# Filler matmuls on TensorE at the first stalls of the mixer phase, written to a column range of one PSUM bank

A Trainium2 kernel in raw Bass, reviewed for correctness before it was run.

## The reference

~~~python
import math
import jax, jax.numpy as jnp
from jax import lax
import numpy as np
D_MODEL = 1024
BATCH = 1
SEQ = 1024
DEPTH = 1
HEAD_DIM = 64
GDN_HEADS = 6
GDN_DIM = GDN_HEADS * HEAD_DIM
GDN_CONV = 4
GDN_CHUNK = 64
NSA_HEADS = 6
NSA_KV_HEADS = 2
NSA_GROUP = NSA_HEADS // NSA_KV_HEADS
NSA_DIM = NSA_HEADS * HEAD_DIM
NSA_KV_DIM = NSA_KV_HEADS * HEAD_DIM
CMP_STRIDE = 16
CMP_LEN = 2 * CMP_STRIDE
SEL_BLOCK = 64
SEL_TOPK = 8
WINDOW = 512
Q_BLOCK = 128
CONV_CH = 256
CONV_WIDTH = 31
MIX_DIM = GDN_DIM + NSA_DIM + CONV_CH
D_FF = 2816
FFN_CONV = 3
ROPE_THETA = 10000.0
EPS = 1e-6
NEG = -1e30
FORCE = 1e4
SPLIT_SIZES = (GDN_DIM, GDN_DIM, GDN_DIM, GDN_DIM, GDN_HEADS, GDN_HEADS,
               NSA_DIM, NSA_KV_DIM, NSA_KV_DIM, NSA_KV_DIM, NSA_KV_DIM, NSA_KV_DIM, NSA_KV_DIM,
               3 * NSA_HEADS, 2 * CONV_CH)
IN_DIM = sum(SPLIT_SIZES)
kernel_name = "hybrid_gdn_nsa_conformer_block"
def rms_norm(x, g):
    xf = x.astype(jnp.float32)
    y = xf * lax.rsqrt(jnp.mean(xf * xf, axis=-1, keepdims=True) + EPS)
    return (y * g.astype(jnp.float32)).astype(x.dtype)
def causal_dwconv(x, w):
    k = w.shape[0]
    xp = jnp.pad(x, ((0, 0), (k - 1, 0), (0, 0)))
    return lax.conv_general_dilated(xp, w[:, None, :].astype(x.dtype), window_strides=(1,), padding='VALID',
                                    dimension_numbers=('NWC', 'WIO', 'NWC'), feature_group_count=x.shape[-1])
def rope_tables(positions):
    inv = 1.0 / (ROPE_THETA ** (jnp.arange(0, HEAD_DIM, 2, dtype=jnp.float32) / HEAD_DIM))
    ang = positions.astype(jnp.float32)[..., None] * inv
    return jnp.cos(ang), jnp.sin(ang)
def apply_rope(x, cos, sin):
    x1, x2 = jnp.split(x.astype(jnp.float32), 2, axis=-1)
    c = cos[:, :, None]
    s = sin[:, :, None]
    return jnp.concatenate([x1 * c - x2 * s, x1 * s + x2 * c], axis=-1).astype(x.dtype)
def masked_softmax(s, valid):
    s = jnp.where(valid, s.astype(jnp.float32), NEG)
    return jnp.where(valid, jax.nn.softmax(s, axis=-1), 0.0)
def gated_deltanet(q, k, v, z, a, b, conv_w, a_log, dt_bias, norm_g):
    bsz, seq, _ = q.shape
    f32 = jnp.float32
    qkv = jax.nn.silu(causal_dwconv(jnp.concatenate([q, k, v], axis=-1), conv_w))
    q, k, v = jnp.split(qkv, 3, axis=-1)
    heads = lambda t: t.reshape(bsz, seq, GDN_HEADS, HEAD_DIM).transpose(0, 2, 1, 3).astype(f32)
    q, k, v = heads(q), heads(k), heads(v)
    q = q * lax.rsqrt(jnp.sum(q * q, -1, keepdims=True) + EPS) * (HEAD_DIM ** -0.5)
    k = k * lax.rsqrt(jnp.sum(k * k, -1, keepdims=True) + EPS)
    beta = jax.nn.sigmoid(b.astype(f32)).transpose(0, 2, 1)
    g = (-jnp.exp(a_log.astype(f32))[:, None]
         * jax.nn.softplus(a.astype(f32) + dt_bias.astype(f32)).transpose(0, 2, 1))
    n_chunks = seq // GDN_CHUNK
    ch = lambda t: t.reshape(bsz, GDN_HEADS, n_chunks, GDN_CHUNK, *t.shape[3:])
    q, k, v, beta, g = ch(q), ch(k), ch(v), ch(beta), ch(g)
    g = jnp.cumsum(g, axis=-1)
    tri = jnp.tril(jnp.ones((GDN_CHUNK, GDN_CHUNK), bool))
    tri_strict = jnp.tril(jnp.ones((GDN_CHUNK, GDN_CHUNK), bool), -1)
    decay = jnp.exp(jnp.where(tri, g[..., :, None] - g[..., None, :], -jnp.inf))
    kk = jnp.einsum('bhnid,bhnjd->bhnij', k, k)
    lower = jnp.where(tri_strict, beta[..., :, None] * kk * decay, 0.0)
    rhs = jnp.concatenate([v * beta[..., None], k * (beta * jnp.exp(g))[..., None]], axis=-1)
    sol = lax.linalg.triangular_solve(jnp.eye(GDN_CHUNK, dtype=f32) + lower, rhs,
                                      left_side=True, lower=True, unit_diagonal=True)
    u, w = jnp.split(sol, 2, axis=-1)
    qk = jnp.einsum('bhnid,bhnjd->bhnij', q, k) * decay
    def step(state, inp):
        q_c, k_c, u_c, w_c, g_c, qk_c = inp
        v_new = u_c - jnp.einsum('bhcd,bhde->bhce', w_c, state)
        o = (jnp.einsum('bhcd,bhde->bhce', q_c * jnp.exp(g_c)[..., None], state)
             + jnp.einsum('bhij,bhje->bhie', qk_c, v_new))
        g_last = g_c[..., -1:]
        state = (state * jnp.exp(g_last)[..., None]
                 + jnp.einsum('bhcd,bhce->bhde', k_c * jnp.exp(g_last - g_c)[..., None], v_new))
        return state, o
    xs = tuple(jnp.moveaxis(t, 2, 0) for t in (q, k, u, w, g, qk))
    state0 = jnp.zeros((bsz, GDN_HEADS, HEAD_DIM, HEAD_DIM), f32)
    _, o = lax.scan(step, state0, xs)
    o = o.transpose(1, 0, 3, 2, 4).reshape(bsz, seq, GDN_HEADS, HEAD_DIM)
    o = rms_norm(o, norm_g) * jax.nn.silu(z.astype(f32).reshape(bsz, seq, GDN_HEADS, HEAD_DIM))
    return o.reshape(bsz, seq, GDN_DIM).astype(z.dtype)
def compress(t, w, pe):
    bsz, seq, h, d = t.shape
    c = t.reshape(bsz, seq // CMP_STRIDE, CMP_STRIDE, h, d)
    blk = jnp.concatenate([c[:, :-1], c[:, 1:]], axis=2) + pe[:, None, :].astype(t.dtype)
    return jnp.einsum('bnlhd,lde->bnhe', blk, w.astype(t.dtype))
def native_sparse_attention(q, k_cmp, v_cmp, k_sel, v_sel, k_win, v_win, gate_logits, cos, sin,
                            w_ck, w_cv, pe_ck, pe_cv):
    bsz, seq, _ = q.shape
    dt = q.dtype
    nqb = seq // Q_BLOCK
    n_cmp = seq // CMP_STRIDE - 1
    n_slc = seq // SEL_BLOCK
    topk = min(SEL_TOPK, n_slc)
    scale = HEAD_DIM ** -0.5
    perm = (1, 0, 3, 4, 2, 5)
    q = apply_rope(q.reshape(bsz, seq, NSA_HEADS, HEAD_DIM), cos, sin)
    q = q.reshape(bsz, nqb, Q_BLOCK, NSA_KV_HEADS, NSA_GROUP, HEAD_DIM).transpose(perm)
    gates = jax.nn.sigmoid(gate_logits).reshape(bsz, nqb, Q_BLOCK, NSA_KV_HEADS, NSA_GROUP, 3).transpose(perm)
    kvh = lambda t: t.reshape(bsz, seq, NSA_KV_HEADS, HEAD_DIM)
    cmp_end = np.arange(n_cmp) * CMP_STRIDE + CMP_LEN - 1
    kc = apply_rope(compress(kvh(k_cmp), w_ck, pe_ck), cos[:, cmp_end], sin[:, cmp_end]).transpose(0, 2, 1, 3)
    vc = compress(kvh(v_cmp), w_cv, pe_cv).transpose(0, 2, 1, 3)
    ks = apply_rope(kvh(k_sel), cos, sin).transpose(0, 2, 1, 3).reshape(bsz, NSA_KV_HEADS, n_slc, SEL_BLOCK, HEAD_DIM)
    vs = kvh(v_sel).transpose(0, 2, 1, 3).reshape(bsz, NSA_KV_HEADS, n_slc, SEL_BLOCK, HEAD_DIM)
    pad = ((0, 0), (0, 0), (WINDOW, 0), (0, 0))
    kw = jnp.pad(apply_rope(kvh(k_win), cos, sin).transpose(0, 2, 1, 3), pad)
    vw = jnp.pad(kvh(v_win).transpose(0, 2, 1, 3), pad)
    cmp_end_j = jnp.asarray(cmp_end)
    ci = np.arange(n_cmp)[:, None] * CMP_STRIDE
    sj = np.arange(n_slc)[None, :] * SEL_BLOCK
    overlap = jnp.asarray(((ci < sj + SEL_BLOCK) & (ci + CMP_LEN > sj)).astype(np.float32))
    slc = jnp.arange(n_slc)
    bi = jnp.arange(bsz)[:, None, None, None]
    hi = jnp.arange(NSA_KV_HEADS)[None, :, None, None]
    span = WINDOW + Q_BLOCK
    def block(inp):
        qi, q_b, g_b = inp
        t = qi * Q_BLOCK + jnp.arange(Q_BLOCK)
        s = jnp.einsum('bhgqd,bhnd->bhgqn', q_b, kc) * scale
        p_c = masked_softmax(s, cmp_end_j[None, :] <= t[:, None])
        o_c = jnp.einsum('bhgqn,bhnd->bhgqd', p_c.astype(dt), vc)
        imp = jnp.einsum('bhgqn,nj->bhqj', p_c, overlap)
        cur = t // SEL_BLOCK
        forced = (slc[None, :] == 0) | (slc[None, :] == cur[:, None]) | (slc[None, :] == cur[:, None] - 1)
        imp = jnp.where(forced, FORCE, jnp.where(slc[None, :] * SEL_BLOCK <= t[:, None], imp, -1.0))
        _, idx = lax.top_k(imp, topk)
        k_g = ks[bi, hi, idx].reshape(bsz, NSA_KV_HEADS, Q_BLOCK, topk * SEL_BLOCK, HEAD_DIM)
        v_g = vs[bi, hi, idx].reshape(bsz, NSA_KV_HEADS, Q_BLOCK, topk * SEL_BLOCK, HEAD_DIM)
        kpos = (idx[..., None] * SEL_BLOCK + jnp.arange(SEL_BLOCK)).reshape(bsz, NSA_KV_HEADS, Q_BLOCK, -1)
        s = jnp.einsum('bhgqd,bhqkd->bhgqk', q_b, k_g) * scale
        p_s = masked_softmax(s, kpos[:, :, None] <= t[:, None])
        o_s = jnp.einsum('bhgqk,bhqkd->bhgqd', p_s.astype(dt), v_g)
        k_b = lax.dynamic_slice_in_dim(kw, qi * Q_BLOCK, span, axis=2)
        v_b = lax.dynamic_slice_in_dim(vw, qi * Q_BLOCK, span, axis=2)
        wpos = qi * Q_BLOCK - WINDOW + jnp.arange(span)
        diff = t[:, None] - wpos[None, :]
        s = jnp.einsum('bhgqd,bhkd->bhgqk', q_b, k_b) * scale
        p_w = masked_softmax(s, (diff >= 0) & (diff < WINDOW) & (wpos[None, :] >= 0))
        o_w = jnp.einsum('bhgqk,bhkd->bhgqd', p_w.astype(dt), v_b)
        return g_b[..., 0:1] * o_c + g_b[..., 1:2] * o_s + g_b[..., 2:3] * o_w
    out = lax.map(block, (jnp.arange(nqb), q, gates))
    return out.transpose(1, 0, 4, 2, 3, 5).reshape(bsz, seq, NSA_DIM)
def conformer_conv(u, dw_w, dw_b, ln_g, ln_b):
    a, gt = jnp.split(u, 2, axis=-1)
    h = causal_dwconv(a * jax.nn.sigmoid(gt), dw_w) + dw_b.astype(u.dtype)
    hf = h.astype(jnp.float32)
    mu = jnp.mean(hf, -1, keepdims=True)
    var = jnp.mean(jnp.square(hf - mu), -1, keepdims=True)
    hf = (hf - mu) * lax.rsqrt(var + EPS) * ln_g.astype(jnp.float32) + ln_b.astype(jnp.float32)
    return jax.nn.silu(hf).astype(u.dtype)
def conv_gated_mlp(x, w_up, conv_w, w_down):
    h = causal_dwconv(x @ w_up, conv_w)
    gt, val = jnp.split(h, 2, axis=-1)
    return (jax.nn.silu(gt) * val) @ w_down
def setup_inputs(seed: int = 0) -> dict:
    key = jax.random.key(seed)
    ks = jax.random.split(key, 26)
    f32 = jnp.float32
    nrm = lambda k, shape, sc: jax.random.normal(k, shape, f32) * sc
    gain = lambda k, n: 1.0 + 0.05 * jax.random.normal(k, (DEPTH, n), f32)
    dt = jnp.exp(jax.random.uniform(ks[10], (DEPTH, GDN_HEADS), f32, math.log(1e-3), math.log(1e-1)))
    return {
        "x": jax.random.normal(ks[0], (BATCH, SEQ, D_MODEL), f32),
        "positions": (jnp.arange(SEQ, dtype=jnp.int32)[None, :]
                      + jax.random.randint(ks[1], (BATCH, 1), 0, SEQ, dtype=jnp.int32)),
        "norm_mix_pre": gain(ks[2], D_MODEL),
        "norm_mix_post": gain(ks[3], D_MODEL),
        "norm_ffn_pre": gain(ks[4], D_MODEL),
        "norm_ffn_post": gain(ks[5], D_MODEL),
        "w_in": nrm(ks[6], (DEPTH, D_MODEL, IN_DIM), D_MODEL ** -0.5),
        "w_out": nrm(ks[7], (DEPTH, MIX_DIM, D_MODEL), MIX_DIM ** -0.5),
        "gdn_conv_w": nrm(ks[8], (DEPTH, GDN_CONV, 3 * GDN_DIM), GDN_CONV ** -0.5),
        "gdn_a_log": jnp.log(jax.random.uniform(ks[9], (DEPTH, GDN_HEADS), f32, 1.0, 16.0)),
        "gdn_dt_bias": dt + jnp.log(-jnp.expm1(-dt)),
        "gdn_norm_g": gain(ks[11], HEAD_DIM),
        "nsa_cmp_wk": nrm(ks[12], (DEPTH, CMP_LEN, HEAD_DIM, HEAD_DIM), (CMP_LEN * HEAD_DIM) ** -0.5),
        "nsa_cmp_wv": nrm(ks[13], (DEPTH, CMP_LEN, HEAD_DIM, HEAD_DIM), (CMP_LEN * HEAD_DIM) ** -0.5),
        "nsa_cmp_pe_k": nrm(ks[14], (DEPTH, CMP_LEN, HEAD_DIM), 0.02),
        "nsa_cmp_pe_v": nrm(ks[15], (DEPTH, CMP_LEN, HEAD_DIM), 0.02),
        "cc_dw_w": nrm(ks[16], (DEPTH, CONV_WIDTH, CONV_CH), CONV_WIDTH ** -0.5),
        "cc_dw_b": nrm(ks[17], (DEPTH, CONV_CH), 0.02),
        "cc_ln_g": gain(ks[18], CONV_CH),
        "cc_ln_b": nrm(ks[19], (DEPTH, CONV_CH), 0.02),
        "ffn_w_up": nrm(ks[20], (DEPTH, D_MODEL, 2 * D_FF), D_MODEL ** -0.5),
        "ffn_conv_w": nrm(ks[21], (DEPTH, FFN_CONV, 2 * D_FF), FFN_CONV ** -0.5),
        "ffn_w_down": nrm(ks[22], (DEPTH, D_FF, D_MODEL), D_FF ** -0.5),
    }
def reference(x, positions, norm_mix_pre, norm_mix_post, norm_ffn_pre, norm_ffn_post, w_in, w_out,
              gdn_conv_w, gdn_a_log, gdn_dt_bias, gdn_norm_g, nsa_cmp_wk, nsa_cmp_wv, nsa_cmp_pe_k,
              nsa_cmp_pe_v, cc_dw_w, cc_dw_b, cc_ln_g, cc_ln_b, ffn_w_up, ffn_conv_w, ffn_w_down):
    cos, sin = rope_tables(positions)
    split_idx = [int(s) for s in np.cumsum(SPLIT_SIZES)[:-1]]
    for l in range(DEPTH):
        h = rms_norm(x, norm_mix_pre[l])
        (gq, gk, gv, gz, ga, gb, nq, nkc, nvc, nks, nvs, nkw, nvw, ngate, cu) = jnp.split(h @ w_in[l], split_idx, axis=-1)
        o_a = gated_deltanet(gq, gk, gv, gz, ga, gb, gdn_conv_w[l], gdn_a_log[l], gdn_dt_bias[l], gdn_norm_g[l])
        o_b = native_sparse_attention(nq, nkc, nvc, nks, nvs, nkw, nvw, ngate, cos, sin,
                                      nsa_cmp_wk[l], nsa_cmp_wv[l], nsa_cmp_pe_k[l], nsa_cmp_pe_v[l])
        o_c = conformer_conv(cu, cc_dw_w[l], cc_dw_b[l], cc_ln_g[l], cc_ln_b[l])
        mix = jnp.concatenate([o_a, o_b, o_c], axis=-1) @ w_out[l]
        x = x + rms_norm(mix, norm_mix_post[l])
        h = rms_norm(x, norm_ffn_pre[l])
        x = x + rms_norm(conv_gated_mlp(h, ffn_w_up[l], ffn_conv_w[l], ffn_w_down[l]), norm_ffn_post[l])
    return x
_drawn_inputs = setup_inputs
def setup_inputs(seed=0):
    import zlib
    import numpy as np
    out = dict(_drawn_inputs(seed))
    spreads = {}
    factors = {'nsa_cmp_pe_k': 22.322, 'nsa_cmp_pe_v': 4.584, 'cc_dw_b': 3.027, 'cc_ln_b': 5.28}
    for name, (base, spread) in spreads.items():
        noise = np.random.default_rng([zlib.crc32(name.encode()), seed]).standard_normal(out[name].shape)
        drawn = base * np.exp(spread * noise) if base else spread * noise
        out[name] = __import__('jax').numpy.asarray(drawn.astype(out[name].dtype))
    for name, factor in factors.items():
        out[name] = (out[name] * factor).astype(out[name].dtype)
    return out
~~~

## The kernel before

This version passed the check below.

Parts that the change does not touch are left out, as marked.

~~~python
import math
from contextlib import ExitStack
import numpy as np
import concourse.bass as bass
from concourse import mybir
F32 = mybir.dt.float32
BF16 = mybir.dt.bfloat16
I32 = mybir.dt.int32
F32R = mybir.dt.float32r
ACT = mybir.ActivationFunctionType
ALU = mybir.AluOpType
AX = mybir.AxisListType
P = 128
S = 1024
D = 1024
NT = S // P
KD = D // P
HD = 64
GH = 6
GDIM = GH * HD
CH = 64
NH = 6
KV = 2
GRP = NH // KV
STRIDE = 16
CLEN = 32
NCMP = S // STRIDE - 1
SLC = 64
NSLC = S // SLC
TOPK = 8
WINDOW = 512
CCH = 256
CW = 31
DFF = 2816
NF = DFF // P
EPS = 1e-6
FORCE = 1e4
NEG = -1e30
THETA = 10000.0
_W = (GDIM, GDIM, GDIM, GDIM, GH, GH, NH * HD, 128, 128, 128, 128, 128, 128, 3 * NH, 2 * CCH)
_O = [sum(_W[:i]) for i in range(len(_W) + 1)]
(C_GQ, C_GK, C_GV, C_GZ, C_GA, C_GB, C_NQ, C_NKC, C_NVC, C_NKS, C_NVS, C_NKW, C_NVW, C_NG, C_CU, IN_DIM) = _O
CM_COLS = ([C_CU, C_CU + CCH, C_CU + P, C_CU + CCH + P] + [C_GQ + P * c for c in range(9)] + [C_GZ + P * c for c in range(3)]
           + [C_NKC, C_NVC])
NU_CM = len(CM_COLS)
U_CONV, U_Z, U_KC = 4, 13, 16
QCOLS = NH * HD + 2 * GH + 3 * NH
PIECES = [("cm", 0), ("cm", 1), ("cm", 2), ("cm", 3), ("cm", 4), ("cm", 5), ("kv", 0), ("cm", 6), ("cm", 7), ("kv", 1),
          ("cm", 8), ("cm", 9), ("kv", 2), ("cm", 10), ("cm", 11), ("kv", 3), ("cm", 12), ("cm", 13), ("cm", 14), ("cm", 15),
          ("q", 2), ("q", 3), ("q", 0), ("q", 1), ("kc", 0), ("kc", 1), ("vc", 0), ("vc", 1)]
PIECE_SEM = [n % 3 for n in range(22)] + [3, 3, 3, 0, 3, 0]
PIECE_USE = [1 + PIECE_SEM[:n].count(c) for n, c in enumerate(PIECE_SEM)]
AFTER_CM = {0: [3], 1: [4], 2: [5, 6], 3: [7], 4: [8, 9], 5: [10], 6: [11, 12], 7: [13], 8: [14, 15], 9: [16], 10: [17], 11: [18],
            12: [19], 15: [20]}
AFTER_KV = {0: [21], 2: [22], 5: [23]}
AFTER_Q = {1: [24], 2: [25], 7: [26, 27]}
TM_STEPS = ([("KV", 0), ("KV", 1)] + [x for t in range(2, NT) for x in (("KV", t), ("T", t - 2))]
            + [("Q", 0), ("T", NT - 2), ("Q", 1), ("T", NT - 1)] + [("Q", t) for t in range(2, NT)])
TAPS = (0, 5, 4, 4) + 9 * (2,) + (5, 6, 6)
# ... lines 60 to 85 left out
SPLIT_W = 1.0 / 64
def inv_freq():
    return (1.0 / (np.float32(THETA) ** (np.arange(0, HD, 2, dtype=np.float32) / np.float32(HD)))).astype(np.float32)
PC_GMIX, PC_GFFN, PC_GCONV, PC_CCW, PC_CCB, PC_LNG, PC_LNB, PC_GNG = 0, 8, 16, 52, 114, 116, 118, 120
PC_FCONV, PC_PEK, PC_PEV = 128, 128 + 3 * 2 * NF, 128 + 3 * 2 * NF + CLEN
CONST_PARTS = 6
BB = 16
NB = CH // BB
BLK_STEP = BB * CH + BB
MAT_STEP = NB * BLK_STEP
LEVELS = 2
INV_PARTS = 4
# ... lines 98 to 114 left out
RANK_PARTS = 4
GROUPS = [(t, kind, kv) for t in range(NT) for kind in (1, 0) for kv in range(KV)]
# ... lines 117 to 145 left out
WO_EARLY = ((0, 0), (0, 1), (0, 2), (1, 0), (1, 1), (1, 2), (0, 3), (1, 3), (0, 4), (1, 4))
THREADS = {
# ... lines 148 to 161 left out
ORDER = (
# ... lines 163 to 173 left out
MIX = [next(_next[name]) for name in ORDER]
assert not any(list(left) for left in _next.values())
HT = NT // 2
CLASSIC = 3
RING = 5
UP_KINDS = "ccsssssssssssssssss"
SEVEN = [j for j in range(CLASSIC, NF) if UP_KINDS[j - CLASSIC] == "s"]
# ... lines 181 to 192 left out
MULTS = up_order()
PRODUCTS = len(MULTS)
UP_ORDER = (
# ... lines 196 to 225 left out
UP_STEPS = [(x[0],) + tuple(int(y) if y.isdigit() else y for y in x[1:].split(".")) for x in UP_ORDER.split()]
LATE = {
# ... lines 228 to 307 left out
def build(nc, a, out, scratch, qkv_mid, act_mid, decay_mid, tri_mid, inv_mid, invt_mid):
    ctx = ExitStack()
    with ctx:
        sem_names = {}
        def sem(name):
            if name not in sem_names:
                sem_names[name] = ctx.enter_context(nc.semaphore(name))
# ... lines 315 to 319 left out
        arena = ctx.enter_context(nc.sbuf_tensor("arena", [P, 53200], F32))
        R = Regions(arena)
# ... lines 322 to 328 left out
        psum = ctx.enter_context(nc.psum_tensor("psum", [P, 8, 512], F32))
# ... lines 330 to 386 left out
        EG = small([NT * GH])
        ED = small([NT * GH])
        EGL = small([NT, 2, 3])
# ... lines 390 to 392 left out
        ident = small([P])
        identb = small([P], BF16)
        prow = R.view(43104, [3, P])
        pcol = small([3 * P])
# ... lines 397 to 447 left out
        SL = mix1([P])
# ... lines 449 to 477 left out
        NBLK = 2 * NB * GH
# ... lines 479 to 563 left out
        HALF = S // 2
# ... lines 565 to 622 left out
        def conf_act(act):
            act.wait_ge(sem("cc_bk"), 1)
            act.wait_ge(sem("cm_done"), NU_CM)
            for c in range(2):
                act.activation(cact[:, c], x_ps[c], ACT.Silu, scale=pcol[:, PC_LNG + c:PC_LNG + c + 1],
                               bias=pcol[:, PC_LNB + c:PC_LNB + c + 1]).then_inc(sem("cc_act"), 1)
        nsa_nt = [s for s in MIX if s[0] == "NT"]
        nsa_p3 = nsa_nt[5::2]
        nsa_pt = [s for s in MIX if s[0] in ("Nq", "Nc2", "Nb", "No") or s in nsa_nt and s not in nsa_p3]
        def pt_use(step):
            return nsa_pt.index(step)
        def nt_at(step):
            if step in nsa_p3:
                return 3, sem("n_p3m"), sem("n_p3"), nsa_p3.index(step)
            return 6, sem("n_ptm"), sem("n_pt"), pt_use(step)
        def nt_turned(eng, step):
            _, turned, _, u = nt_at(step)
            eng.wait_ge(turned, u + 1)
        def probs(u):
# ... lines 642 to 654 left out
        LO, HI = slice(0, CH), slice(CH, P)
        O_AT = (HI, LO)
# ... lines 657 to 784 left out
        def mixer_pool(pool, inv):
# ... lines 786 to 822 left out
            def V(t, part):
# ... lines 824 to 830 left out
                for j in ((1, 2, 3), (4, 5, 6, 7), (8, 9, 10, 11), (12, 13, 14))[part]:
                    n = BB - 1 - j
                    step = blk_tmp[:, 0:j * n].rearrange("p (r i) -> p r i", r=j)
                    inv.settle(pool)
                    inv.up(pool.tensor_tensor(step, bc(blk_Y[:, 0:j, j], 2, n), bc(blk_U[:, j, j + 1:BB], 1, j), ALU.mult))
                    inv.settle(pool)
                    inv.up(pool.tensor_tensor(blk_Y[:, 0:j, j + 1:BB], blk_Y[:, 0:j, j + 1:BB], step, ALU.subtract))
                if part == INV_PARTS - 1:
                    inv.settle(pool)
# ... lines 840 to 862 left out
        WO_DVE = (3, 5, 7)
        WO_IN = {0: wo_st[0], 4: wo_st[0], 7: wo_st[0], 1: wo_st[1], 3: wo_st[1], 6: wo_st[1], 2: wo_land[0], 5: wo_land[1]}
# ... lines 865 to 874 left out
        def run(steps):
            for step in MIX:
                if step[0] in steps:
                    steps[step[0]](*step[1:])
        def mixer_act(act):
            flat = lambda x: x.rearrange("p h d -> p (h d)")
# ... lines 881 to 972 left out
            def NT_(*of):
                x = nsa_nt.index(("NT",) + of)
                nt_turned(act, ("NT",) + of)
                bank, _, done, _ = nt_at(("NT",) + of)
# ... lines 977 to 987 left out
            def WO(c):
# ... lines 989 to 993 left out
                if c == 3:
                    nt_turned(act, nsa_nt[-1])
                if c == 6:
                    act.wait_ge(sem("b_S"), 4 * NT)
# ... lines 998 to 1121 left out
                        then(v.memset(pg[:, 0:1], 0.0))
                    then(v.tensor_reduce(pg[:, 1:1 + CH], pcs, AX.X, ALU.add))
                    then(v.tensor_reduce(imp, pg[:, 1:1 + CH].rearrange("p (j i) -> p j i", i=4), AX.X, ALU.add))
                elif part == 1:
                    then(v.tensor_tensor(imp, imp, pg[:, 0:CH].rearrange("p (j i) -> p j i", i=4)[:, :, 0], ALU.add))
                    then(v.tensor_tensor(imp, imp, scored[:, i4], ALU.mult))
                    then(v.tensor_tensor(imp, imp, forced[:, i4], ALU.add))
                elif part == 2:
                    then(v.tensor_tensor(cmpe, of_i, of_j, ALU.is_equal))
                    then(v.tensor_tensor(cmpe, cmpe, tri, ALU.mult))
                    then(v.tensor_tensor(cmpg, of_i, of_j, ALU.is_gt))
                else:
                    then(v.tensor_tensor(cmpg, cmpg, cmpe, ALU.add))
                    then(v.tensor_reduce(rank, cmpg, AX.X, ALU.add))
                    if kv == 0 and i4:
                        v.wait_ge(*late("n_seen", t - 4))
                    v.tensor_scalar(selb[:, kv], rank, float(TOPK), NEG, ALU.is_ge, ALU.mult).then_inc(sem("n_sel"), 1)
            def Ns(t, kind, h):
                k0, k1 = key_blocks(t, kind)
                u = s_use(t, kind, h)
                n = (k1 - k0) * P
                v.wait_ge(sem("n_sm"), u + 1)
                hidden = win[:, 5 * P - n:]
                if kind == 0 and t >= 4:
                    hidden = seen[:, h // GRP, S - n:]
                    if h == 0:
                        v.wait_ge(*late("n_seen", t - 3))
                v.tensor_tensor_reduce(out=s_psum(u, n), in0=s_psum(u, n), in1=hidden, scale=-1.0, scalar=-NEG, op0=ALU.add, op1=ALU.min,
                                       accum_out=nmx[:, u % 2:u % 2 + 1]).then_inc(sem("n_mx"), 1)
            def Nb(t, kind):
                v.wait_ge(sem("n_exp"), s_use(t, kind, NH - 1) + 1)
                then(v.reciprocal(coef, psums[:, NH * kind:NH * kind + NH]))
                then(v.tensor_tensor(coef, coef, gates[:, t, :, 1 + kind], ALU.mult))
                v.wait_ge(sem("n_ptm"), pt_use(("Nb", t, kind)) + 1)
                if kind and t:
                    v.wait_ge(sem("n_ptm"), pt_use(("No", t - 1)) + 1)
                elif kind == 0:
                    v.wait_ge(sem("n_acc"), 2 * t + 1)
                grouped = lambda ap: ap.rearrange("p (k g) d -> p k g d", k=KV)
                v.tensor_tensor(grouped(oacc if kind else otmp), psum[:, 6, 0:GDIM].rearrange("p (g k d) -> p k g d", g=GRP, k=KV),
                                grouped(bc(coef, 2, HD)), ALU.mult).then_inc(sem("n_pt"), 1)
            def WL(c):
                if c in WO_DVE:
                    v.wait_ge(*late("wo_hi", c + 1))
                    v.tensor_tensor(wo_q[c], WO_IN[c], wo_p[c], ALU.subtract).then_inc(late("wo_lv")[0], 1)
            def WM(t):
                mix_split_lo(v, t)
            run(dict(WL=WL, WM=WM, I1=I1, I2=I2, C2=C2, A1r=A1r, A1n=A1n, A2b=A2b, A3b=A3b, M=M, X=X, XT=XT, B1=B1, B2=B2, C1r=C1r,
                     C1n=C1n, Nc1=Nc1, Nc1b=Nc1b, Nc3=Nc3, Nr=Nr, Ns=Ns, Nb=Nb))
        def mixer_pe(pe):
            def I0():
                pe.wait_ge(sem("graw"), 1)
                pe.wait_ge(sem("mix_consts"), 1)
                pe.wait_ge(sem("cat_out"), 4)
                for i, m in enumerate((Ucum, SL, half_ones[0], half_ones[1])):
                    pe.matmul(psum[:, 2, 64 * i:64 * i + 48], m, graw, start=True, stop=True)
                ins = pe.matmul(psum[0:NT * GH, 2, 384:512], graw, Ucum, start=True, stop=True)
                ins.then_inc(sem("gp_cum"), 1)
            def compress(cat, w, col, load, done):
                pe.wait_ge(sem(load), 32)
                for l in range(CLEN):
                    for rows, out_rows in zip((LO, HI), ck_rows):
                        half, at_ = divmod(l, STRIDE)
                        lhs = cat[rows, half, at_ * (S // STRIDE) + half:at_ * (S // STRIDE) + half + NCMP]
                        ins = pe.matmul(psum[out_rows, 3, col:col + HD], lhs, w[rows, l], start=l == 0, stop=l == CLEN - 1)
                ins.then_inc(sem(done), 1)
            def I1():
                pe.wait_ge(sem("cat_out"), 4)
                compress(kcat, wck, 0, "wck_in", "kc_mm")
            def I2():
                pe.wait_ge(*late("kc_lo", 1))
                pe.wait_ge(sem("gp_exp"), 8)
                pe.transpose(psum[:, 2, 256:256 + KV * CH], kctf, ident).then_inc(sem("kcT_mm"), 1)
            def IV():
                pe.wait_ge(sem("kc_mul"), 4)
                compress(vcat, wcv, HD, "wcv_in", "vc_mm")
            def blocks(bank, src, s):
                for p in range(3):
                    ins = pe.transpose(psum[:, bank, p * P:(p + 1) * P], src[:, p * P:(p + 1) * P], ident)
                return ins.then_inc(sem(s), 1)
            flat = lambda x: x.rearrange("p h d -> p (h d)")
            def A1a(t):
                if t >= 2:
                    pe.wait_ge(sem("g_uw"), 2 * (t - 1))
                elif t:
                    pe.wait_ge(sem("g_QTc"), 1)
                    pe.wait_ge(sem("g_LT"), 1)
                else:
                    pe.wait_ge(sem("cat_out"), 2)
                pe.wait_ge(*late(f"qk_in{t % 2}", 16 * (t // 2 + 1)))
                for i in range(2):
                    for p in range(3):
                        ins = pe.transpose(psum[:, i, p * P:(p + 1) * P], qkt[t % 2][:, 3 * i + p], ident)
                ins.then_inc(sem("g_qk"), 1)
            def A1b(t):
                pe.wait_ge(sem("g_n"), 2 * t + 2)
                for p in range(3):
                    ins = pe.transpose(psum[:, 0, p * P:(p + 1) * P], qkt[t % 2][:, 6 + p], ident)
                ins.then_inc(sem("g_v"), 1)
            def A2a(t):
                blocks(1, flat(kn), "g_t1")
            def A2b(t):
                pe.wait_ge(sem("g_kT"), t + 1)
                blocks(1, flat(qn), "g_t2")
                pe.wait_ge(sem("g_vt"), t + 1)
                pe.wait_ge(sem("g_kq"), t + 1)
                blocks(0, flat(qg), "g_t2")
            own = Count(sem("pe_half"))
            def quarters(product, s):
                for swap in range(2):
                    for h in range(GH):
                        par = (LO, HI)[h % 2]
                        ins = product(h, par, (LO, HI)[h % 2 ^ swap])
                    if swap == 0:
                        own.up(ins)
                        own.settle(pe)
                ins.then_inc(sem(s), 1)
            def per_chunk(out, lhs, rhs, start=True):
                for h in range(GH):
                    for rows in (LO, HI):
                        ins = pe.matmul(out[rows, h * CH:(h + 1) * CH], lhs[rows, h], rhs[rows, h], start=start, stop=True,
                                        skip_group_check=True)
                return ins
            def A3b(t):
                pe.wait_ge(sem("g_qgT"), t + 1)
                pe.wait_ge(sem("g_qT"), t + 1)
                for swap in range(2):
                    for h in range(GH):
                        par, rows = (LO, HI)[h % 2], (LO, HI)[h % 2 ^ swap]
                        ins = pe.matmul(psum[rows, h % 2, h // 2 * P:(h // 2 + 1) * P].rearrange("p (x c) -> p x c", x=2),
                                        kTn[par, h // 2, rows], kqT[par, :, h // 2, rows], start=True, stop=True)
                ins.then_inc(sem("g_qk2"), 1)
            def M(t, l):
                if l == 0:
                    if t + 1 < NT:
                        pe.wait_ge(sem("g_QTc"), t + 2)
                        pe.wait_ge(sem("g_LT"), t + 2)
                    else:
                        pe.wait_ge(sem("g_uw"), 2 * t)
                    pe.wait_ge(*late("inv_in", 64 * (t + 1)))
                else:
                    pe.wait_ge(sem("g_Tc"), LEVELS * t + l)
                    pe.wait_ge(sem("g_X"), t + 1)
                per_chunk(psum[:, 0, :], LTc[t % 2], Xc).then_inc(sem("g_M"), 1)
            def X(t):
                pe.wait_ge(sem("g_MIc"), LEVELS * t + 1)
                per_chunk(psum[:, 1, :], Tc, MIc).then_inc(sem("g_Xm"), 1)
            def XT(t, l):
                pe.wait_ge(sem("g_MIc"), LEVELS * t + l + 1)
                per_chunk(psum[:, 0, :], MIc, Tc).then_inc(sem("g_Tm"), 1)
            def A4(t):
                pe.wait_ge(sem("g_Tc"), LEVELS * (t + 1))
                pe.wait_ge(sem("g_kk2"), t + 1)
                per_chunk(psum[:, 0, :], Tc, vt[t % 2]).then_inc(sem("g_uwm"), 1)
                quarters(lambda h, par, rows: pe.matmul(psum[par, 1, (h // 2) * P + rows.start:(h // 2) * P + rows.stop],
                                                        kg[t % 2][rows, h], Tc[rows, h], start=True, stop=True), "g_uwm")
            def B1(t, c):
                n = 2 * t + c
                rows = (LO, HI)[c]
                pe.wait_ge(sem("g_uw"), 2 * t + 2)
                if n:
                    pe.wait_ge(sem("b_S"), 2 * n)
                else:
                    pe.wait_ge(sem("gp_exp"), 8)
                    pe.wait_ge(sem("kc_mul"), 4)
                    pe.wait_ge(sem("kcT_out"), 1)
                    pe.wait_ge(sem("vc_out"), 6)
                if c == 0 and t:
                    pe.wait_ge(sem("c_m"), 2 * t)
                for p in range(3):
                    ins = pe.matmul(psum[:, 2, p * P:(p + 1) * P], nwq[t % 2][:, p, 2 * c:2 * c + 2].rearrange("p a d -> p (a d)"), Sbd[:, p],
                                    start=p == 0, stop=True, skip_group_check=True)
                ins.then_inc(sem("b_vm"), 1)
            def B2(t, c):
                rows = (LO, HI)[c]
                pe.wait_ge(sem("c_oc"), 2 * t + c + 1)
                pe.wait_ge(sem("c_sq"), 2 * t + c + 1)
                if c == 0:
                    pe.wait_ge(*late("g_kd", t + 1))
                for h in range(GH):
                    ins = pe.matmul(psum[(LO, HI)[h % 2], 2, h // 2 * CH:(h // 2 + 1) * CH], kdec[t % 2][rows, h], vn[rows, h],
                                    start=h < 2, stop=True, skip_group_check=True)
                ins.then_inc(sem("b_dm"), 1)
            def B3(t, c):
                rows = (LO, HI)[c]
                pe.wait_ge(sem("g_QTc"), t + 1)
                pe.wait_ge(sem("b_vn"), 2 * t + c + 1)
                for h in range(GH):
                    ins = pe.matmul(psum[O_AT[c], 2, h * CH:(h + 1) * CH], QTc[t % 2][rows, h], vn[rows, h], start=False, stop=True,
                                    skip_group_check=True)
                ins.then_inc(sem("b_o"), 1)
            def C2(t):
                pe.wait_ge(sem("c_on"), t + 1)
                pe.wait_ge(sem("b_S"), 4 * t + 4)
                blocks(2, flat(on), "c_tp")
            def pt_free(step):
                u = pt_use(step)
                if u:
                    pe.wait_ge(sem("n_pt"), u)
            def Nq(t, kv):
                pt_free(("Nq", t, kv))
                if t == kv == 0:
                    pe.wait_ge(sem("cc_act"), 2)
                pe.wait_ge(sem("q_lo"), t + 1)
                for g in range(GRP):
                    ins = pe.transpose(psum[:, 6, g * P:(g + 1) * P], qsf[t][:, GRP * kv + g], ident)
                ins.then_inc(sem("n_ptm"), 1)
            def Nc1(t):
                pe.wait_ge(sem("n_pt"), pt_use(("Nq", t, 1)) + 1)
                if t:
                    pe.wait_ge(sem("n_exp"), 2 * NH * t)
                else:
                    pe.wait_ge(sem("kcT_out"), 1)
                o = psum[:, 4, 0:GDIM].rearrange("p (h c) -> p h c", h=NH)
                pe.matmul(o, identb, bc(cmask[:, t], 1, NH), start=True, stop=True, skip_group_check=True)
                for h in range(NH):
                    ins = pe.matmul(o[:, h], qstk[h // GRP][:, h % GRP], kcs[:, h // GRP], start=False, stop=True, skip_group_check=True)
                ins.then_inc(sem("n_cm"), 1)
            def Nc2(t):
                pt_free(("Nc2", t))
                pe.wait_ge(sem("n_pc0"), 1) if t == 0 else pe.wait_ge(sem("n_pcn"), t + 1)
                for p in range(3):
                    ins = pe.transpose(psum[:, 6, p * P:(p + 1) * P], csc.rearrange("p h c -> p (h c)")[:, p * P:(p + 1) * P], ident)
                ins.then_inc(sem("n_ptm"), 1)
            def Nc3(t):
                u = pt_use(("Nc2", t))
                pe.wait_ge(sem("n_pt"), u + 1)
                if t == 0:
                    pe.wait_ge(sem("vcbd_in"), 32)
                pe.wait_ge(*late("n_ou", 2 * (4 * t + 2)))
                for p in range(3):
                    ins = pe.matmul(psum[:, 7, p * P:(p + 1) * P], ptc[:, p], vcbd[:, p], start=True, stop=True)
                ins.then_inc(late("n_cv")[0], 1)
            def Ns(t, kind, h):
                k0, k1 = key_blocks(t, kind)
                u = s_use(t, kind, h)
                kv, g = divmod(h, GRP)
                if u % (2 * NH) == 0:
                    pe.wait_ge(sem("n_csc"), t + 1)
                elif s_before(u) is not None:
                    pe.wait_ge(sem("n_exp"), s_before(u) + 1)
                for c0 in range(k0, k1, 4):
                    c1 = min(c0 + 4, k1)
                    bank = s_banks[u][(c0 - k0) // 4]
                    o = psum[:, bank, 0:(c1 - c0) * P]
                    ins = pe.matmul(o, qstk[kv][:, g], kT[:, KV * kind + kv, c0 * P:c1 * P], start=True, stop=True, skip_group_check=True)
                ins.then_inc(sem("n_sm"), 1)
            def NT_(t, kind, kv, b):
                step = ("NT", t, kind, kv, b)
                bank, turned, done, n = nt_at(step)
                if step == nsa_p3[0]:
                    pe.wait_ge(sem("kc_mul"), 4)
                    pe.wait_ge(sem("vc_out"), 6)
                if n:
                    pe.wait_ge(done, n)
                u = s_use(t, kind, GRP * kv)
                pe.wait_ge(sem("n_exp"), u + GRP)
                k0, _ = key_blocks(t, kind)
                for g in range(GRP):
                    ins = pe.transpose(psum[:, bank, g * P:(g + 1) * P], probs(u + g)[:, (b - k0) * P:(b - k0 + 1) * P], ident)
                ins.then_inc(turned, 1)
            def NV(t, kind, kv, b):
                _, _, done, u = nt_at(("NT", t, kind, kv, b))
                pe.wait_ge(done, u + 1)
                x = nsa_nt.index(("NT", t, kind, kv, b))
                n = GROUPS.index((t, kind, kv))
                k0, k1 = key_blocks(t, kind)
                if b == k0:
                    if (kind, kv) == (0, 0):
                        pe.wait_ge(sem("n_ot"), t + 1)
                    elif n:
                        pe.wait_ge(*late("n_ou", 2 * n))
                for tok in (LO, HI):
                    ins = pe.matmul(psum[tok, 7, 0:GDIM // 2], val[:, b, kind, HD * kv:HD * (kv + 1)], pt[x % 2][:, :, tok],
                                    start=b == k0, stop=True, skip_group_check=True)
                if b == k1 - 1:
                    ins.then_inc(sem("n_om"), 1)
            def Nb(t, kind):
                pt_free(("Nb", t, kind))
                pe.wait_ge(*late("n_ou", 2 * (GROUPS.index((t, kind, 1)) + 1)))
                for g in range(GRP):
                    ins = pe.transpose(psum[:, 6, g * P:(g + 1) * P], ot[:, g], ident)
                ins.then_inc(sem("n_ptm"), 1)
            def No(t):
                pt_free(("No", t))
                pe.wait_ge(sem("n_acc"), 2 * t + 2)
                for p in range(3):
                    ins = pe.transpose(psum[:, 6, p * P:(p + 1) * P], flat(oacc)[:, p * P:(p + 1) * P], ident)
                ins.then_inc(sem("n_ptm"), 1)
            def WP(t, k):
                if t == k == 0:
                    pe.wait_ge(sem("g_uw"), 2 * NT)
                wout_product(pe, t, [k], k == 0, False)
            run(dict(WP=WP, I0=I0, I1=I1, IV=IV, I2=I2, A1a=A1a, A1b=A1b, A2a=A2a, A2b=A2b, A3b=A3b, M=M, X=X, XT=XT, A4=A4, B1=B1, B2=B2, B3=B3,
                     C2=C2, Nq=Nq, Nc1=Nc1, Nc2=Nc2, Nc3=Nc3, Ns=Ns, NT=NT_, NV=NV, Nb=Nb, No=No))
        def mix_split_hi(act, t):
            act.wait_ge(sem("c_m"), 2 * t + 2)
            act.wait_ge(sem("n_pt"), pt_use(("No", t)) + 1)
            act.wait_ge(sem("cc_act"), 2)
            if t >= 4:
                act.wait_ge(*late("wo_mm", max(x for x in range(t) if mixp_of(x) == mixp_of(t)) + 1))
# ... lines 1423 to 1428 left out
        def wout_product(pe, t, ks, first, last):
# ... lines 1430 to 1432 left out
            for k in ks:
                if t < 2:
                    wo_ready(pe, k)
                for x, w in ((mix_p[mixp_of(t)], wo_p[k]), (mix_q[:, :, t * P:(t + 1) * P], wo_q[k])):
                    for n in range(2):
                        ins = pe.matmul(wm_ps[WM_SLOT[t]][:, n * 512:(n + 1) * 512], x[:, k], w[:, n * 512:(n + 1) * 512],
                                        start=first and k == ks[0] and w is wo_p[k], stop=True, skip_group_check=True)
            if last:
                ins.then_inc(late("wo_mm")[0], 1)
            return ins
        WM_SLOT = (0, 1, 2, 0, 1, 0, 1, 2)
        W_STEPS = ("S3 P0 P1 N0 S4 N1 H0 P2 S5 H1 N2 P3 S6 H2 N3 P4 S7 H3 N4 P5 H4 N5 X0 H5 X1 X2 P6 P7 N6 N7 H6 H7").split()
        W_LAST = (0, 1, 6, 3, 4, 5, 2, 7)
# ... lines 1446 to 1449 left out
        def wout_loads(sp):
# ... lines 1451 to 1458 left out
            for c, used in ((4, 0), (3, 1)):
                wo_ready(sp, used)
                wo_load(c)
            nt_turned(sp, nsa_nt[-1])
            wo_load(5)
            for c, used in ((6, 3), (7, 4)):
# ... lines 1465 to 1527 left out
        def up_products(pe, u, halves, ks=range(KD)):
            j, g = divmod(u, 2)
            for k in ks:
                for w, x in ((up_p[up_slot(u)], h2_p), (up_q[up_slot(u)], h2_q)):
                    for h in halves:
                        ins = pe.matmul(up_ps[j % 2][:, g, h * 512:(h + 1) * 512], w[:, k], x[:, h, k],
                                        start=k == 0 and x is h2_p, stop=True, skip_group_check=True)
            return ins
        def wout_pe(pe):
# ... lines 1537 to 1550 left out
            for t in range(2):
                wout_product(pe, t, range(len([x for x in WO_EARLY if x[0] == t]), KD), False, True)
            for t in range(2, NT - 2):
                before = KD - 1 if t == 2 else 2
                wout_product(pe, t, range(before), True, False)
                turn(t - 2)
                wout_product(pe, t, range(before, KD), False, True)
            for n, k in enumerate(W_LAST):
                wout_product(pe, NT - 2, [k], n == 0, n == KD - 1)
# ... lines 1560 to 1572 left out
        NU = 2 * NF
# ... lines 1574 to 1583 left out
        def up_run(steps):
            for step in UP_STEPS:
                if step[0] in steps:
                    steps[step[0]](*step[1:])
        def of_kind(*letters):
            return [x[1:] for x in UP_STEPS if x[0] in letters]
        CONVS, TAPS_UP, SUMS, U_COPIES, C_ADDS = of_kind("v"), of_kind("t"), of_kind("s"), of_kind("k"), of_kind("a")
        TAPS_ONE, SILUS, PRODS, LOWS, T_LOS, T_HIS = of_kind("c"), of_kind("y"), of_kind("p"), [x for x in UP_STEPS if x[0] in "Ll"], of_kind("T"), of_kind("H")
        T_MADE = [x[:2] for x in UP_STEPS if x[0] in "WS"]
# ... lines 1593 to 1685 left out
        HIGHS = [x for x in UP_STEPS if x[0] in "Uh"]
# ... lines 1687 to 1748 left out
        def up_dve(v):
# ... lines 1750 to 1759 left out
            T_FROM = {5: (0, 0), 7: (0, 1), 6: (1, 1), 4: (1, 0)}
# ... lines 1761 to 1812 left out
        def up_pe(pe):
# ... lines 1814 to 1819 left out
            for n, (i, j) in enumerate(MULTS):
# ... lines 1821 to 1835 left out
                for k in range(HT):
                    if j in SEVEN:
                        for w, x in ((slab_p[n % RING], x_p[i]), (slab_q[n % RING], x_q[i])):
                            ins = pe.matmul(mult_ps(i, j), w[:, k], x[:, k], start=k == 0 and x is x_p[i] and i in (1, 2, 5),
                                            stop=True, skip_group_check=True)
                    else:
                        g, kh = divmod((A1, A2, B1, B2).index(i), 2)
                        for w, h in ((slab_p[n % RING], h2_p), (slab_q[n % RING], h2_q)):
                            for th, part in enumerate((left, right)):
                                ins = pe.matmul(c_ps(g, j)[:, part], w[:, k], x_quad(h, kh, th)[:, k],
                                                start=k == 0 and h is h2_p and kh == 0, stop=True, skip_group_check=True)
                ins.then_inc(late("up_mm")[0], 1)
        DN = 2 * NF
# ... lines 1849 to 1874 left out
        RELOADS = [NF * m + k for m in range(2) for k in range(CLASSIC, NF - 1)]
# ... lines 1876 to 2014 left out
        def down_pe(pe):
            def pair(kk, t, first, last, cols=(0, 1)):
                s = kk % 4
                tok = slice((t % HT) * P, (t % HT + 1) * P)
                for x, w in ((ap_p[s], dn_p[s]), (ap_q[s], dn_q[s])):
                    for n in cols:
                        ins = pe.matmul(dn_ps[t % HT][:, n * 512:(n + 1) * 512], x[:, tok], w[:, n * 512:(n + 1) * 512],
                                        start=first and x is ap_p[s], stop=True, skip_group_check=True)
                if last:
                    ins.then_inc(late("dn_t")[0], 1)
# ... lines 2025 to 2149 left out
        def kt_copy(act, t):
            act.wait_ge(sem("kT_done"), t + 1)
            act.activation(kT[:, :, t * P:(t + 1) * P], tm_bank("T", t).rearrange("p (w c) -> p w c", w=2 * KV), ACT.Copy)\
                .then_inc(sem("kT_out"), 1)
        def tm_bank(*step):
            return psum[:, TM_STEPS.index(step) % 4, :]
        def tm_free(pe, n):
            if n < 4:
# ... lines 2158 to 2170 left out
        def _(sp):
# ... lines 2172 to 2194 left out
            sp.dma_start(pos_i[:, 0:NT], a["positions"][0].rearrange("(t p) -> p t", p=P),
                         allow_slow_non_contiguous=True).then_inc(sem("pos_in"), 16)
            for rows in ck_rows:
                sp.dma_start(pos_i[rows, NT:NT + 1],
                             a["positions"][0, CLEN - 1:S].rearrange("(n o) -> n o", o=1)[0:(NCMP - 1) * STRIDE + 1:STRIDE, :],
                             allow_slow_non_contiguous=True
                             ).then_inc(sem("pos_in"), 16)
            sp.dma_start(inv_t, a["inv"][0].partition_broadcast(P)).then_inc(sem("pos_in"), 16)
# ... lines 2203 to 2214 left out
        def _(pool):
# ... lines 2216 to 2221 left out
            own.up(pool.memset(ident, 0.0))
            own.up(pool.memset(identb, 0.0))
            own.settle(pool)
            for m in (ident, identb):
                pool.affine_select(out=m, in_=m, compare_op=ALU.not_equal, fill=1.0, base=0,
                                   pattern=[[-1, P]], channel_multiplier=1).then_inc(sem("ident_ready"), 1)
# ... lines 2228 to 2365 left out
        def _(v):
# ... lines 2367 to 2420 left out
            for t in range(4, NT):
                scaled_row(t)
                h_lo(v, t - 1)
                for step in rope_steps[t]:
                    step()
            rope_sine()
            h_lo(v, NT - 1)
# ... lines 2428 to 2529 left out
        def _(pe):
            def unit(i, blocks=((0, 512), (512, 1024))):
# ... lines 2532 to 2541 left out
                for k in range(KD):
                    for w, x in ((p, h_p), (q, h_q)):
                        for c0, c1 in blocks:
                            ins = pe.matmul(cm_ps[i % 2][:, c0:c1], w[:, k], x[:, k, c0:c1],
                                            start=k == 0 and x is h_p, stop=True, skip_group_check=True)
                if c1 == S:
                    ins.then_inc(sem("cm_done"), 1)
# ... lines 2549 to 2570 left out
            for n, (name, t) in enumerate(TM_STEPS):
# ... lines 2572 to 2578 left out
                for k in range(KD):
                    if t == 0 and k % 2 == 0:
                        pe.wait_ge(sem("w_lo"), 1 + max(PIECES.index((name.lower(), c)) for c in range(k // 2 + 1)))
                    for side, x in enumerate((h_p, h_q)):
                        ins = pe.matmul(tm_bank(name, t)[:, 0:n_cols], x[:, k, tok], w[k // 2][side][:, k % 2],
                                        start=k == 0 and x is h_p, stop=True, skip_group_check=True)
                ins.then_inc(sem("tm_done"), 1)
            conf_transposes(pe)
# ... lines 2587 to 2593 left out
INPUTS = ["x", "positions", "norm_mix_pre", "norm_mix_post", "norm_ffn_pre", "norm_ffn_post", "w_in", "w_out",
          "gdn_conv_w", "gdn_a_log", "gdn_dt_bias", "gdn_norm_g", "nsa_cmp_wk", "nsa_cmp_wv", "nsa_cmp_pe_k",
          "nsa_cmp_pe_v", "cc_dw_w", "cc_dw_b", "cc_ln_g", "cc_ln_b", "ffn_w_up", "ffn_conv_w", "ffn_w_down"]
def kernel(**inputs):
# ... lines 2598 to 2601 left out
    for name in INPUTS:
        v = np.ascontiguousarray(inputs[name])
        arrays["in_" + name] = v
        a[name] = nc.dram_tensor("in_" + name, v.shape, mybir.dt.from_np(v.dtype), kind="ExternalInput").ap()
    inv = inv_freq().reshape(1, HD // 2)
    arrays["inv_freq"] = inv
    a["inv"] = nc.dram_tensor("inv_freq", inv.shape, F32, kind="ExternalInput").ap()
    out = nc.dram_tensor("out_0", (1, S, D), F32, kind="ExternalOutput").ap()
    scratch = nc.dram_tensor("x_mid", (S, D), F32, kind="Internal").ap()
    qkv_mid = nc.dram_tensor("qkv_mid", (9, P, S), F32, kind="Internal").ap()
    act_mid = nc.dram_tensor("act_mid", (NF, P, S), F32, kind="Internal").ap()
    tri_mid, inv_mid, invt_mid = [nc.dram_tensor(name, (2, 2 * GH * MAT_STEP), F32, kind="Internal").ap()
                                  for name in ("tri_mid", "inv_mid", "invt_mid")]
    decay_mid = nc.dram_tensor("decay_mid", (NT * GH, P), F32, kind="Internal").ap()
# ... lines 2616 to 2619 left out
~~~

## The change

The change keeps TensorE active while the mixer's first chunks wait for other engines, so that the clock gate does not fall back to half rate. A helper, `keep_busy(n)`, issues n identity-by-identity bf16 matmuls into columns 256:384 of PSUM bank 3, and nobody reads the result. It runs once in each of four steps, before that step's waits: `A3b(0)`, `Nc2(0)`, the first `Ns` and the first `NT`. The counts 11, 15, 8 and 12 are sized to the stalls.

~~~diff
--- before.py
+++ after.py
@@ -1168,8 +1168,11 @@
                 mix_split_lo(v, t)
             run(dict(WL=WL, WM=WM, I1=I1, I2=I2, C2=C2, A1r=A1r, A1n=A1n, A2b=A2b, A3b=A3b, M=M, X=X, XT=XT, B1=B1, B2=B2, C1r=C1r,
                      C1n=C1n, Nc1=Nc1, Nc1b=Nc1b, Nc3=Nc3, Nr=Nr, Ns=Ns, Nb=Nb))
         def mixer_pe(pe):
+            def keep_busy(n):
+                for _ in range(n):
+                    pe.matmul(psum[:, 3, 2 * P:3 * P], identb, identb, start=True, stop=True)
             def I0():
                 pe.wait_ge(sem("graw"), 1)
                 pe.wait_ge(sem("mix_consts"), 1)
                 pe.wait_ge(sem("cat_out"), 4)
@@ -1242,8 +1245,10 @@
                         ins = pe.matmul(out[rows, h * CH:(h + 1) * CH], lhs[rows, h], rhs[rows, h], start=start, stop=True,
                                         skip_group_check=True)
                 return ins
             def A3b(t):
+                if t == 0:
+                    keep_busy(11)
                 pe.wait_ge(sem("g_qgT"), t + 1)
                 pe.wait_ge(sem("g_qT"), t + 1)
                 for swap in range(2):
                     for h in range(GH):
@@ -1337,8 +1342,10 @@
                 for h in range(NH):
                     ins = pe.matmul(o[:, h], qstk[h // GRP][:, h % GRP], kcs[:, h // GRP], start=False, stop=True, skip_group_check=True)
                 ins.then_inc(sem("n_cm"), 1)
             def Nc2(t):
+                if t == 0:
+                    keep_busy(15)
                 pt_free(("Nc2", t))
                 pe.wait_ge(sem("n_pc0"), 1) if t == 0 else pe.wait_ge(sem("n_pcn"), t + 1)
                 for p in range(3):
                     ins = pe.transpose(psum[:, 6, p * P:(p + 1) * P], csc.rearrange("p h c -> p (h c)")[:, p * P:(p + 1) * P], ident)
@@ -1355,8 +1362,10 @@
             def Ns(t, kind, h):
                 k0, k1 = key_blocks(t, kind)
                 u = s_use(t, kind, h)
                 kv, g = divmod(h, GRP)
+                if u == 0:
+                    keep_busy(8)
                 if u % (2 * NH) == 0:
                     pe.wait_ge(sem("n_csc"), t + 1)
                 elif s_before(u) is not None:
                     pe.wait_ge(sem("n_exp"), s_before(u) + 1)
@@ -1368,8 +1377,10 @@
                 ins.then_inc(sem("n_sm"), 1)
             def NT_(t, kind, kv, b):
                 step = ("NT", t, kind, kv, b)
                 bank, turned, done, n = nt_at(step)
+                if step == nsa_nt[0]:
+                    keep_busy(12)
                 if step == nsa_p3[0]:
                     pe.wait_ge(sem("kc_mul"), 4)
                     pe.wait_ge(sem("vc_out"), 6)
                 if n:
~~~

## The check

The check is the build for the chip, then a run in the instruction-level simulator with its race detector on. The run must end, and the outputs must be finite and agree with the reference within bounds. The ways it can end:

A. it passes
B. a data race: two accesses to the same memory (SBUF, PSUM or DRAM) that nothing orders, a PSUM bank conflict among them
C. a semaphore race: a wait that different increments can meet, or an increment or clear that is not ordered with a wait and can change what the wait sees
D. deadlock or hang: instructions wait on each other for ever, whether the build finds the cycle, the simulator stops, or the run times out
E. NaN or inf turns up in an output or on the way
F. wrong values: finite, but they differ from the reference by more than the check allows
G. a read of memory that was never written or still holds another tile's data, or an access out of bounds
H. the build refuses the kernel: no space, an operand or instruction that the hardware rules do not allow, or a check of the builder such as low-precision accumulation
I. the chip stops the program with an error

## The review, before the run

**What the filler touches.** It reads `identb` and writes `psum[:, 3, 2 * P:3 * P]` on all 128 partitions. It adds no semaphore wait or increment, so every existing count is unchanged and no new deadlock or semaphore race can arise.

**Operands.** `identb` comes from `small([P], BF16)`, and `Nc1` uses it for every t, so it stays live. It is built by Pool in the prologue, and `I0` waits on `mix_consts` as well as `graw` and `cat_out`. A 128x128 bf16 product into 128 fp32 columns fits one bank. `start=True, stop=True` matches the calls in `I0`, so a build refusal is unlikely.

**Values and has_written.** `start=True` clears the written bits of all of bank 3. In the mixer's first steps, the only accumulation there is `compress`, which runs its 32 steps without interruption inside `I1` or `IV`. The filler sits at the head of other steps, so it cannot split that group. The kc and vc results occupy columns 0:64 and 64:128, and their data is not overwritten. Nothing reads 256:384 before an `NT` transpose rewrites it. Wrong values or NaN are unlikely.

**Bank 3 as the `NT` target.** `nsa_p3 = nsa_nt[5::2]`. Token tile 0 has one key block, two kinds and two kv heads, so it holds NT indices 0 to 3. The first bank 3 transpose therefore belongs to t=1. `Nc2(0)`, the first `Ns` and `nsa_nt[0]` all come earlier, because `Nc3(0)` must precede the kind-0 products of tile 0. No filler lands on a live `pt` transpose.

**Bank 3 against readers of kc and vc.** This is the doubtful place. Disjoint columns do not help. The Trainium skill's PSUM page says that two engines on the same bank and quadrant collide, even at different addresses. The kernel already follows that rule:
- `IV` writes columns 64:128 but first does `pe.wait_ge(sem("kc_mul"), 4)`, although kc sits in 0:64.
- `nsa_p3[0]` waits for `kc_mul` 4 and `vc_out` 6 before it uses bank 3.

The filler has neither wait. It also runs ahead of its own step's waits, so it is ordered only by what TensorE waited for in earlier steps.

Two windows matter. The first runs from `I1`'s `kc_mm` until `kc_mul` is known on TensorE, which `IV` closes. The second runs from `IV`'s `vc_mm` until the six `vc_out` reads are known. The visible guards for that one are `B1(0,0)`, `nsa_p3[0]` and, indirectly, `vcbd_in` in `Nc3(0)`.

- **`A3b(0)`** precedes `M`, `X`, `A4` and `B1(0,0)`, so `B1`'s `vc_out` wait comes too late for it. In its own thread, its last earlier waits are `g_kT`, `g_vt` and `g_kq` in `A2b(0)`. These cover the vc reads only if the reading engine finished them before those increments. The `vc` pieces follow the last Q step (`AFTER_Q` 7: pieces 26, 27), so `IV` plausibly falls near this point.
- **`Nc2(0)`, first `Ns`, `nsa_nt[0]`** follow `Nc1(0)`, which waits on `kcT_out`, so kc is closed. For vc, only an earlier wait such as `n_pt` after `Nq(0,1)` can help, and only if the vc copies precede it on the same engine.

`ORDER` and the vc copy code are not shown, so an indirect chain may close all of this. No visible line does so directly. Choosing 256:384 protects data by column, while the hazard is per bank.

**Earlier bank 3 use.** The projection phase also used bank 3. `I0` and `I1` wait for `cat_out` 4, which covers `A3b(0)` if `I0` comes first.

**Least trust:** `keep_busy(11)` in `A3b(0)` against the kc and vc reads of bank 3, then the same write in the three later steps of the list above, before `vc_out` is awaited.

Chances: A 42, B 51, C 1, D 1, E 0.5, F 1.5, G 1, H 1.5, I 0.5.

Forecast: B

## The result

The version failed with a data race.

~~~text
PsumBankConflict: PSUM bank conflict (core 0): PE WRITE(psum) and the earlier Activation READ(psum) both use PSUM bank 3, partitions 0-31, and nothing orders them: the earlier instruction is Activation instruction #175 and engine PE is only synchronized with Activation instructions through #172. Two engines may not access one 2048-byte PSUM bank within the same 32-partition quadrant at the same time, reads included and whether or not their bytes overlap (here partitions 0-62 on Activation and 0-127 on PE): the bank is one single-ported RAM per partition and the hardware does not arbitrate. On trn2 the NEFF runs to completion and NRT reports TRAINIUM_NC_ERROR_TYPE_PSUM_COLLISION (NRT_EXEC_COMPLETED_WITH_ERR, code 1004), a colliding read can return corrupted data and a colliding Activation or DVE write is mostly dropped; measured for every pairing of a PE write, an Activation read or write and a DVE read or write in one block, clean across quadrants and across banks. Order the two with a semaphore wait, or put them on different banks. (neuron-cc's scheduler fences such pairs, in a pass concourse does not run; Tile serializes the accesses to each PSUM bank.)
Prior Instruction I-2513 : ACT Activation out=[dt.float32@arena_set+24960:[[53200, 63], [1, 64]]] in=[dt.float32@psum_set+1600:[[4096, 63], [1, 64]], 0, 1, 0] func=ActivationFunctionType.Copy  update:S[vc_out]++1
Current Instruction I-8412 :  PE Matmult out=[dt.float32@psum_set+1792:[[4096, 128], [1, 128]]] in=[dt.bfloat16@arena_set+102720:[[106400, 128], [1, 128]], dt.bfloat16@arena_set+102720:[[106400, 128], [1, 128]]] start_tensor_calc=True stop_tensor_calc=True tile_size=(128, 128) tile_position=(0, 0) 
~~~

## The repair

A later version passed the same check. Against the failing version:

~~~diff
--- before.py
+++ after.py
@@ -1358,18 +1358,20 @@
                 pe.wait_ge(*late("n_ou", 2 * (4 * t + 2)))
                 for p in range(3):
                     ins = pe.matmul(psum[:, 7, p * P:(p + 1) * P], ptc[:, p], vcbd[:, p], start=True, stop=True)
                 ins.then_inc(late("n_cv")[0], 1)
             def Ns(t, kind, h):
                 k0, k1 = key_blocks(t, kind)
                 u = s_use(t, kind, h)
                 kv, g = divmod(h, GRP)
                 if u == 0:
+                    pe.wait_ge(sem("kc_mul"), 4)
+                    pe.wait_ge(sem("vc_out"), 6)
                     keep_busy(8)
                 if u % (2 * NH) == 0:
                     pe.wait_ge(sem("n_csc"), t + 1)
                 elif s_before(u) is not None:
                     pe.wait_ge(sem("n_exp"), s_before(u) + 1)
                 for c0 in range(k0, k1, 4):
                     c1 = min(c0 + 4, k1)
                     bank = s_banks[u][(c0 - k0) // 4]
                     o = psum[:, bank, 0:(c1 - c0) * P]
~~~

## Why

**The two accesses.** The message decodes with the declaration `nc.psum_tensor("psum", [P, 8, 512], F32)`. Bank 3 starts at element 3 × 512 = 1536.
- The Activation read at `psum_set+1600` is bank 3, columns 64:128, on 63 partitions. `NCMP` is 1024 / 16 − 1 = 63, and `compress(vcat, wcv, HD, "wcv_in", "vc_mm")` writes at column `HD` = 64. So this copies part of the compressed values out, and it increments `vc_out`.
- The PE write at `psum_set+1792` is bank 3, columns 256:384, on 128 partitions. Both inputs are the same bf16 address. This is `pe.matmul(psum[:, 3, 2 * P:3 * P], identb, identb, start=True, stop=True)` in `keep_busy`.

The columns are disjoint, but the bank and the partitions 0-31 are shared, and PSUM ordering goes by bank and quadrant.

**Order of events.** `IV` issues the value products on TensorE and increments `vc_mm`. Activation copies part of the result out as instruction #175. TensorE goes on, and `keep_busy` is called ahead of its step's own waits, so only earlier waits can order it. Those reach Activation #172, three instructions short of the read. No wait between `IV` and the filler covers this read. The read happened to come first in this run, and nothing forced that.

**Which call.** The message does not name one; the repair narrows it. A wait placed in the first `Ns` cannot order anything earlier in TensorE's program. The repaired version passed, so the failing filler is the one in the first `Ns` or one behind it in TensorE's order. The repair also cannot have put the `vc_out` wait ahead of `IV`. TensorE would then stop at that wait before issuing the products whose copies raise the count, and that version passed. The filler in the first `Ns` therefore runs after `IV`, and `B1(0,0)` with its `vc_out` wait cannot stand before it, or the added wait would have changed nothing. It is the likeliest site.

**The repair.**
- `pe.wait_ge(sem("vc_out"), 6)` removes the fault. It is the count that `B1(0,0)` and `nsa_p3[0]` already use, and the conflicting read increments that semaphore. TensorE cannot enter this filler, or any behind it, until six increments have arrived. This is real ordering between the engines, so it cures the collision and does not merely silence the checker.
- `pe.wait_ge(sem("kc_mul"), 4)` has nothing to do with this report. `IV` waits for the same count earlier on TensorE, before it produces the values that are read here.

The filler of `nsa_nt[0]` follows the first `Ns`, because `NT` waits on `n_exp`, which the scores of `Ns` feed. It inherits the wait. `A3b(0)` and `Nc2(0)` got no wait of their own. The passing run shows that each was ordered already or lies behind the new wait.

**Not settled.** `ORDER` and the copy code are not printed, so it is open whether `A3b(0)` and `Nc2(0)` come before `IV`, after the first `Ns`, or are ordered by another chain. Whether the fillers gain any time, before or after the added wait, is not shown.

## On a chip

Yes, whenever the two accesses overlap in time. The Trainium skill's PSUM page says that a TensorE write and a ScalarE read on one bank and quadrant are not arbitrated: the run ends with status 1004 and the colliding read mostly returns wrong data, here part of the compressed values. Whether they would overlap on a given chip run was not run; the tool message states the same consequences.

## The review in hindsight

The forecast was right, and so was the cause: a filler write to bank 3 unordered with the copies of the compressed values. The deciding step was to compare the new write with the guards the kernel already had, `pe.wait_ge(sem("vc_out"), 6)` in `B1(0,0)` and `nsa_p3[0]`, and to note "The filler has neither wait" and that it stands ahead of its own step's waits.

The ranking is not borne out. The review gave the least trust to `keep_busy(11)` in `A3b(0)`, in part on the ground that "`IV` plausibly falls near this point". The repair points to the first `Ns` or a filler behind it. The first `Ns` stood second there, as one of "the three later steps"; an earlier bullet had named it and left its vc ordering open. The order of steps that would settle this is not printed, so the review could not have fixed the site from the visible code.

## What to carry to other kernels

When an engine gets an extra PSUM write, even one whose result nobody reads, check it by bank and 32-partition quadrant, not by columns alone. List every engine that still reads or writes that bank, and find the wait on the writing engine that covers each. If other users of the bank already wait for a drain count, the new write needs that wait, or another that covers the same accesses, in front of it; a wait placed after it, later in the same step, does not order it.
